# A change to a kernel

A Trainium2 kernel in raw Bass. Each change is traced through the code before it is run; then its result is given, and at the end why.

## The inputs

From the reference program:

~~~python
D_MODEL = 1024
BATCH = 1
SEQ = 512
DEPTH = 4
N_MIXERS = 3
EXPAND = 2
D_INNER = EXPAND * D_MODEL
POOL_WINDOWS = (2, 4, 8, 16)
N_POOL_GROUPS = len(POOL_WINDOWS)
POOL_GROUP = D_INNER // N_POOL_GROUPS
CONV_WIDTH = 3
N_HEADS = 16
QK_NOPE_DIM = 128
QK_ROPE_DIM = 64
V_HEAD_DIM = D_INNER // N_HEADS
Q_LORA_RANK = 384
KV_LORA_RANK = 256
MLA_IN_DIM = Q_LORA_RANK + KV_LORA_RANK + QK_ROPE_DIM + D_INNER
ATTN_SCALE = (QK_NOPE_DIM + QK_ROPE_DIM) ** -0.5
ROPE_BASE = 10000.0
Q_BLOCK = 128
NORM_EPS = 1e-6
MAX_POS_OFFSET = 1024
N_POOL = (DEPTH + 2) // 3
N_CONV = (DEPTH + 1) // 3
N_MLA = DEPTH // 3
DEPTH_2 = 1
HEAD_DIM = 64
SWA_HEADS = 4
SWA_KV_HEADS = 2
SWA_WINDOW = 128
SWA_BLOCK = 128
MOBA_HEADS = 4
MOBA_BLOCK = 256
MOBA_TOPK = 3
MOBA_QCHUNK = 64
DN_HEADS = 4
DN_HEAD_DIM = 128
DN_CONV = 4
DN_CHUNK = 64
D_FF = 2816
FFN_CONV = 3
NEG_INF = -1e30
SWA_Q = SWA_HEADS * HEAD_DIM
SWA_KV = SWA_KV_HEADS * HEAD_DIM
MOBA_W = MOBA_HEADS * HEAD_DIM
def setup_inputs(seed=0):
    out = dict(first_inputs(seed))
    for name, value in second_inputs(seed + 1).items():
        if name != "x":
            out[name + "_2"] = value
    return out
def setup_inputs(seed=0):
    import zlib
    import numpy as np
    out = dict(_drawn_inputs(seed))
    spreads = {}
    factors = {'mla_norm': 8.0,
     'mla_q_norm': 8.0,
     'mla_kv_norm': 8.0,
     'swa_sinks_2': 64.0,
     'ffn_conv_b_2': 3.436}
    for name, (base, spread) in spreads.items():
        noise = np.random.default_rng([zlib.crc32(name.encode()), seed]).standard_normal(out[name].shape)
        drawn = base * np.exp(spread * noise) if base else spread * noise
        out[name] = __import__('jax').numpy.asarray(drawn.astype(out[name].dtype))
    for name, factor in factors.items():
        out[name] = (out[name] * factor).astype(out[name].dtype)
    return out
~~~

## The kernel

This version passes the check below. Parts that the changes do not touch are left out, as marked.

~~~python
import concourse.bass as bass
import concourse.mybir as mybir
from contextlib import ExitStack
F32 = mybir.dt.float32
F32R = mybir.dt.float32r
I32 = mybir.dt.int32
ALU = mybir.AluOpType
ACT = mybir.ActivationFunctionType
AX = mybir.AxisListType
P = 128
S = 512
D = 1024
# ... lines 13 to 24 left out
LEVELS = 6
CHUNK = 64
SLOPES = [2.0 ** -(i + 1) for i in range(8)]
SLOPES_SWA, SLOPES_MOBA = SLOPES[0::2], SLOPES[1::2]
# ... lines 29 to 32 left out
PARAMS = {}
# ... lines 34 to 55 left out
class Count:
# ... lines 57 to 64 left out
        self.i, self.per, self.first = i, per, self.n
    def leave(self, times):
        assert self.n == self.first + self.per, (self.n, self.first, self.per)
        self.n, self.i = self.first + self.per * times, None
# ... lines 69 to 72 left out
        self.made = 0
    def next(self, name):
        assert self.names[self.made] == name, (self.names[self.made], name)
        self.made += 1
        return self.made
    def __getitem__(self, name):
        return self.value[name]
def mixer_order():
    order = [("dve", "ydt"), ("act", "tanh"), ("pe", "colsum"), ("act", "e1"), ("act", "ln"), ("act", "nega"),
             ("act", "sqrt"), ("dve", "beta"), ("dve", "g"), ("dve", "rc"), ("pe", "rnt"), ("dve", "rn"),
# ... lines 83 to 97 stand in the diff
    slot = 0
    for c in range(8):
        order += [("pe", ("nv", c)), ("act", ("vn", c)), ("pe", ("o", c)), ("act", ("oc", c))]
        if c < 7:
            order += [("pe", ("su", c)), ("dve", ("st", c))]
        for _ in range(4 if c < 7 else 4 + 3):
            if slot < n_blocks:
                order += [("pe", ("s", slot)), ("dve", ("mx", slot)), ("act", ("ex", slot))]
            if 1 <= slot <= n_blocks:
                order += [("dve", ("nr", slot - 1))]
            if 2 <= slot <= n_blocks + 1:
                order += [("pe", ("t", slot - 2)), ("act", ("pc", slot - 2))]
            if slot >= 3:
                order += [("pe", ("pv", slot - 3))]
                if (slot - 3) % 8 == 7:
                    order += [("act", ("mc", (slot - 3) // 8))]
# ... lines 114 to 137 left out
    per["pool1"] = per["pool0"]
    return sum(per[p] for p in phases) + RING
def program(nc, x_in, stream, params_in, consts_in, consts2_in, pos_in, out, phases):
    ctx = ExitStack()
    with ctx:
        def sb(name, shape, dt=F32, on=ctx):
            return on.enter_context(nc.sbuf_tensor(name, shape, dt))
        def sem(name):
# ... lines 146 to 158 stand in the diff
        w_stage = sb("w_stage", [P, RING, S])
        w_hi = sb("w_hi", [P, RING, S], F32R)
        w_lo = sb("w_lo", [P, RING, S], F32R)
        params = sb("params_sb", [P, NPARAMS])
        consts = sb("consts_sb", [P, NCONSTS])
        ones = sb("ones", [P, P])
        rstd = sb("rstd", [P, S])
        std = sb("std", [P, S])
# ... lines 167 to 204 left out
        vt = sb("vt", [P, 2, S], F32, over)
# ... lines 206 to 218 left out
        kf = sb("kf", [P, 4, S], F32, over)
        qf = sb("qf", [P, 4, S], F32, over)
        vf = sb("vf", [P, 4, S], F32, over)
        zc = sb("zc", [P, 4, S], F32, over)
        cpad = sb("cpad", [P, 4 + S], F32, over)
        rows = sb("rows", [P, S], F32, over)
# ... lines 225 to 229 left out
        xt = sb("xt", [P, 4, 4, P], F32, over)
# ... lines 231 to 233 left out
        vbeta = sb("vbeta", [P, 4, 4, P], F32, over)
        kdec = sb("kdec", [P, 4, 4, P], F32, over)
# ... lines 236 to 239 left out
        cy = sb("cy", [P, 2, S], F32, over)
        cols = sb("cols", [P, 4, 68], F32, over)
        rc = sb("rc", [P, 32], F32, over)
        ceg = sb("ceg", [P, 4, 4], F32, over)
        cbe = sb("cbe", [P, 4, 4], F32, over)
        ckd = sb("ckd", [P, 4, 4], F32, over)
        absy, rn = cy[:, 0, :], cy[:, 1, :]
        egl = sb("egl", [P, 4, 8], F32, over)
# ... lines 248 to 254 stand in the diff
        aux = ctx.enter_context(nc.psum_tensor("aux", [P, 4, S], F32))
        loaded = [sem("loaded0"), sem("loaded1")]
        set_up = sem("set_up")
        x_loaded = [sem(f"x_loaded{h}") for h in range(4)]
        stored = sem("stored")
        stage_free = sem("stage_free")
        hi_done = sem("hi_done")
        slot_free = sem("slot_free")
# ... lines 263 to 298 left out
        mix_pe, mix_dve, mix_act = sem("mix_pe"), sem("mix_dve"), sem("mix_act")
        order = mixer_order()
        PE_STEP, DVE_STEP, ACT_STEP = (Steps([name for eng, name in order if eng == e]) for e in ("pe", "dve", "act"))
        def banks(i):
            return proj[:, i, :] if i < BANKS else aux[:, i - BANKS, :]
        def blocks_of(ap):
            return ap.rearrange("p (b k) -> p b k", k=P)
# ... lines 306 to 312 stand in the diff
            return tile, qb, half, first * P, (qb + 1 - first) * P
        block = ctx.enter_context(nc.Block())
        def par(name, f):
            at = f + PARAMS[name]
            return params[:, bass.ds(at, 1)]
        def con(name, n=1, at=0):
            return consts[:, CONSTS[name] + at:CONSTS[name] + at + n]
# ... lines 320 to 346 left out
        def _(pool):
            pool.memset(ones[:, :], 1.0).then_inc(stage_free, RING)
            def lo(i, s):
                pool.wait_ge(hi_done, i * RING + (s + 1))
                pool.tensor_tensor(w_lo[:, s, :], w_stage[:, s, :], w_hi[:, s, :].bitcast(F32),
                                   ALU.subtract).then_inc(stage_free, 1)
# ... lines 353 to 358 left out
        def _(pe):
# ... lines 360 to 362 left out
            def products(bank, blocks, rhs, first_wait=None, hold=False):
# ... lines 364 to 368 left out
                for b in range(blocks):
# ... lines 370 to 374 left out
                    cols = slice(b % 4 * P, b % 4 * P + P)
# ... lines 376 to 378 left out
                    mm = pe.matmul(o, w_lo[:, slot, cols], hi, start=False, stop=(b == blocks - 1))
                    if (b % 4 == 3 or b == blocks - 1) and not hold:
                        mm.then_inc(slot_free, 1)
# ... lines 382 to 406 left out
            def latent_attention():
# ... lines 408 to 421 left out
                pe.matmul(aux[:, 2, :], con("fold", P), tk[:, :], start=True, stop=True).then_inc(extra_done, 1)
                pe.wait_ge(lat_done, 5)
                of_lat = lambda first: (lambda k: (lat_h[:, first + k, :], lat_l[:, first + k, :]))
                def kv_tokens():
                    pe.wait_ge(taken, tile.now(1))
                    bank, slot = tile.n % BANKS, unit.n % RING
                    for blk in range(4):
                        toks = slice(blk * P, blk * P + P)
                        o = proj[:, bank, toks]
                        for k in range(2):
                            cols = slice((2 + k) * P, (3 + k) * P)
                            pe.matmul(o, lat_h[:, 3 + k, toks], w_hi[:, slot, cols], start=(k == 0), stop=False)
                            pe.matmul(o, lat_l[:, 3 + k, toks], w_hi[:, slot, cols], start=False, stop=False)
                            mm = pe.matmul(o, lat_h[:, 3 + k, toks], w_lo[:, slot, cols], start=False, stop=(k == 1))
                    mm.then_inc(slot_free, 1)
# ... lines 437 to 449 left out
                def turn(qb):
# ... lines 451 to 453 left out
                    at = qb * (qb + 1) // 2
                    for kb in range(qb + 1):
                        mm = pe.transpose(aux[:, 3, kb * P:kb * P + P], pr[:, at + kb, :], con("ident", P))
                    mm.then_inc(turned, 1)
                def head(b, nxt, z):
# ... lines 459 to 470 left out
                    if z:
                        pe.wait_ge(og_done, heads.now())
# ... lines 473 to 480 left out
                    for qb in range(4):
                        for kb in range(qb + 1):
                            mm = pe.matmul(aux[:, 0, qb * P:qb * P + P], vt[:, b, kb * P:kb * P + P],
                                           pt[:, qb * (qb + 1) // 2 + kb, :], start=(kb == 0), stop=(kb == qb))
                    mm.then_inc(heads_done, 1)
                    heads.up()
                def first_scores(b):
                    pe.wait_ge(taken, tile.now() + BANKS)
                    scores(b, 0)
                    scores(b, 1)
                ex, tr, z_tiles, heads = Count(), Count(), Count(), Count()
                q_up(); q_up(); k_up(); kv_tokens()
                first_scores(0)
                with Rolled(pe, 7, {unit: 8, tile: 8, ex: 8, tr: 8, z_tiles: 1, heads: 2}):
                    head(0, True, False)
# ... lines 496 to 502 stand in the diff
                def spread_row(h, b, rows_of, n, row):
                    return pe.matmul(head_bank(h, b), consts[0:n, CONSTS["ident"] + row:CONSTS["ident"] + row + 1]
                                     .broadcast_to([n, P]), rows_of[0:n, :], start=True, stop=True)
                def per_block(h, b, stationary, moving, turn=False):
                    for blk in range(4):
                        o = blocks_of(head_bank(h, b))[:, blk, :]
                        if turn:
                            mm = pe.transpose(o, moving(blk), con("ident", P))
# ... lines 511 to 555 stand in the diff
            def small_columns():
                pe.wait_ge(heads_in, 24)
                pe.wait_ge(taken, tile.now() + BANKS)
                for blk in range(4):
                    for i in range(8):
                        c = blk * 8 + i
                        mm = pe.matmul(banks(0)[:, c:c + 1], squares8[:, i, blk * P:blk * P + P], ones[:, 0:1],
                                       start=True, stop=True)
                mm.then_inc(mix_pe, 1)
                PE_STEP.next("colsum")
                pe.wait_ge(mix_dve, DVE_STEP["rc"])
                for blk in range(4):
                    mm = pe.transpose(banks(1)[0:8, blk * P:blk * P + P], rc[:, blk * 8:blk * 8 + 8], con("ident", P))
                mm.then_inc(mix_pe, 1)
                PE_STEP.next("rnt")
                for blk in range(4):
                    mm = pe.transpose(banks(2)[:, blk * 68:blk * 68 + 68], rows[0:68, blk * P:blk * P + P],
                                      consts[0:68, CONSTS["ident"]:CONSTS["ident"] + 68])
                mm.then_inc(mix_pe, 1)
                PE_STEP.next("rowt")
                pe.wait_ge(mix_dve, DVE_STEP["cd"])
            def chunk(c):
                blk, r = c // 2, CHUNK * (c % 2)
                toks = slice(c * CHUNK, c * CHUNK + CHUNK)
                if c == 0:
                    pe.wait_ge(mix_act, ACT_STEP["avc", 3])
                else:
                    pe.wait_ge(mix_dve, DVE_STEP["st", c - 1])
                    pe.wait_ge(mix_act, ACT_STEP["oc", c - 1])
                for h in range(4):
                    o = banks(0)[r:r + CHUNK, h * P:h * P + P]
                    mm = pe.matmul(o, xt[:, h, blk, r:r + CHUNK], vbeta[:, h, blk, :], start=(h == 0), stop=(c == 0),
                                   skip_group_check=True)
                    if c:
                        mm = pe.matmul(o, vf[:, h, toks], state[:, h, :], start=False, stop=True,
                                       skip_group_check=True)
                mm.then_inc(mix_pe, 1)
# ... lines 593 to 597 left out
                pe.wait_ge(mix_act, ACT_STEP["vn", c])
                for h in range(4):
                    mm = pe.matmul(banks(2)[:, h * CHUNK:h * CHUNK + CHUNK], vnew[r:r + CHUNK, h * P:h * P + P],
                                   blocks_of(kf[:, h, :])[r:r + CHUNK, blk, r:r + CHUNK],
                                   start=(c == 0 and h == 0), stop=True, skip_group_check=True)
                mm.then_inc(mix_pe, 1)
                PE_STEP.next(("o", c))
                if c < 7:
                    for h in range(4):
                        mm = pe.matmul(banks(1)[:, h * P:h * P + P], kdec[r:r + CHUNK, h, blk, :],
                                       vnew[r:r + CHUNK, h * P:h * P + P], start=(h == 0), stop=True,
                                       skip_group_check=True)
                    mm.then_inc(mix_pe, 1)
                    PE_STEP.next(("su", c))
            def attend(slot):
                n = slot
                if n < 32:
                    tl, qb, half, first, w = attention_block(n)
# ... lines 616 to 618 left out
                    if n >= 2:
                        pe.wait_ge(mix_dve, DVE_STEP["mx", n - 2])
                    pe.matmul(banks(3 + n % 2)[:, 0:w], q[:, qb * P:qb * P + P], k[:, first:first + w],
                              start=True, stop=True).then_inc(mix_pe, 1)
                    PE_STEP.next(("s", n))
                n = slot - 2
                if 0 <= n < 32:
                    w = attention_block(n)[4]
                    pe.wait_ge(mix_dve, DVE_STEP["nr", n])
                    if n:
                        pe.wait_ge(mix_act, ACT_STEP["pc", n - 1])
                    for kb in range(w // P):
                        mm = pe.transpose(banks(5)[:, kb * P:kb * P + P], score_bufs[n % 3][:, kb, :], con("ident", P))
                    mm.then_inc(mix_pe, 1)
                    PE_STEP.next(("t", n))
                n = slot - 3
                if 0 <= n < 32:
                    tl, qb, half, first, w = attention_block(n)
                    head = 2 * (tl % 2) + half
                    at = 64 * (head // 2) if tl < 2 else P + 64 * head
                    if n % 8 == 0 and tl >= 2:
                        pe.wait_ge(mix_act, ACT_STEP["mc", tl - 2])
# ... lines 641 to 655 stand in the diff
                        pe.wait_ge(mix_act, ACT_STEP["avc", blk - 2])
                    for i, v in enumerate((a_kv[:, 1, :], b_v[:, 0, :], b_v[:, 1, :])):
                        mm = pe.transpose(banks(4 * (blk % 2) + 1)[:, i * P:i * P + P], v[:, blk * P:blk * P + P], con("ident", P))
                    mm.then_inc(mix_pe, 1)
                    PE_STEP.next(("av", blk))
                slot = 0
                for c in range(8):
                    chunk(c)
# ... lines 664 to 666 left out
                pe.wait_ge(mix_act, ACT_STEP["osq", 3])
                for blk in range(4):
                    for h in range(4):
                        mm = pe.matmul(banks(0)[:, blk * 4 + h:blk * 4 + h + 1], osq[:, h, blk * P:blk * P + P], ones[:, 0:1],
                                       start=True, stop=True)
                mm.then_inc(mix_pe, 1)
                PE_STEP.next("osum")
                pe.wait_ge(mix_dve, DVE_STEP["orc"])
                for blk in range(4):
                    mm = pe.transpose(banks(1)[0:4, blk * P:blk * P + P], rc[:, blk * 4:blk * 4 + 4], con("ident", P))
                mm.then_inc(mix_pe, 1)
                PE_STEP.next("ornt")
                for h in range(4):
                    pe.wait_ge(mix_dve, DVE_STEP["orn"] if h < 2 else DVE_STEP["on", h - 2])
                    pe.matmul(banks(2 + h % 2), consts[0:4, CONSTS["ident"] + h:CONSTS["ident"] + h + 1]
                              .broadcast_to([4, P]), rn[0:4, :], start=True, stop=True).then_inc(mix_pe, 1)
# ... lines 683 to 720 left out
        def _(act):
            unit, tile = Count(), Count()
            sqs, hs, stds, als, prods, silus, gates, xs = (Count() for _ in range(8))
            def his(n):
                for _ in range(n):
# ... lines 726 to 732 left out
                    act.activation(w_hi[:, u % RING, :], w_stage[:, u % RING, :], ACT.Copy).then_inc(hi_done, 1)
# ... lines 734 to 739 left out
            def residual_tile(f, gain):
                square(x[:, f, :])
                if gain:
                    act.activation(xh[:, f, :], x[:, f, :], ACT.Identity, scale=par(gain, f)).then_inc(xh_done, 1)
                    hs.up()
            def deviation():
                stds.up()
                act.wait_ge(stat_done, stds.n)
                act.activation(std[:, :], aux[:, 0, :], ACT.Sqrt, bias=con("eps"), scale=1.0 / D).then_inc(std_done, 1)
# ... lines 749 to 763 left out
            def operand(slot, wait, value):
                act.wait_ge(wait, value)
                act.activation(act_h[:, slot, :], prod[:, :], ACT.Copy).then_inc(ah_done, 1)
            def latent_attention(gain):
# ... lines 768 to 778 left out
                for bank, n in ((0, 384), (1, 256)):
# ... lines 780 to 783 left out
                    act.activation(std[:, :], aux[:, bank, :], ACT.Sqrt, bias=con("eps"), scale=1.0 / n).then_inc(std_done, 1)
                for f in range(5):
# ... lines 786 to 789 left out
                    act.activation(lat_h[:, f, :], lat[:, f, :], ACT.Identity, scale=gain_f).then_inc(lath_done, 1)
# ... lines 791 to 799 left out
                def expo(qb):
                    at, n = qb * (qb + 1) // 2, qb + 1
# ... lines 802 to 831 left out
                for k in range(IT):
                    if k == 0:
                        act.wait_ge(og_done, IT)
                    act.activation(act_h[:, k, :], og[:, k, :], ACT.Copy).then_inc(ah_done, 1)
            def hybrid_mixer():
                act.dma_start(consts2[:, :], consts2_in).then_inc(consts2_loaded, 16)
                ins = Count()
                def conv_tile(n, to, square_to=None):
# ... lines 840 to 842 left out
                    if square_to is not None:
                        act.wait_ge(heads_in, ins.now())
# ... lines 845 to 862 left out
                def made(i, name):
                    i.then_inc(mix_act, 1)
                    act.wait_ge(mix_act, ACT_STEP.next(name))
                act.wait_ge(mix_dve, DVE_STEP["ydt"])
                made(act.activation(raw[0:4, :], raw[0:4, :], ACT.Tanh, scale=0.5), "tanh")
                made(act.activation(absy[32:36, :], absy[32:36, :], ACT.Exp, scale=-1.0), "e1")
                made(act.activation(absy[32:36, :], absy[32:36, :], ACT.Ln, bias=ones[32:36, 0:1]), "ln")
                made(act.activation(nega[32:36, :], params[32:36, PARAMS["a_log"]:PARAMS["a_log"] + 1], ACT.Exp), "nega")
                act.wait_ge(mix_pe, PE_STEP["colsum"])
                made(act.activation(rc[:, :], banks(0)[:, 0:32], ACT.Sqrt, bias=con("eps")), "sqrt")
                act.wait_ge(mix_dve, DVE_STEP["cols"])
# ... lines 874 to 900 stand in the diff
                        tl, qb, half, first, w = attention_block(n)
                        s = score_rows[n % 3][:, 0:w]
                        act.wait_ge(mix_dve, DVE_STEP["mx", n])
                        e = act.activation(s, s, ACT.Exp, bias=soft[:, n % 3, 0:1], accum_out=soft[:, n % 3, 1:2])
                        if tl < 2:
                            head = PARAMS["sinks"] + 2 * tl + half
                            e = act.activation(soft[:, n % 3, 2:3], params[:, head:head + 1], ACT.Exp, bias=soft[:, n % 3, 0:1])
                        made(e, ("ex", n))
                    n = slot - 2
                    if 0 <= n < 32:
                        w = attention_block(n)[4]
                        act.wait_ge(mix_pe, PE_STEP["t", n])
                        made(act.activation(e_mat[:, n % 2, 0:w // P, :], blocks_of(banks(5)[:, 0:w]), ACT.Copy), ("pc", n))
                    n = slot - 3
                    if 0 <= n < 32 and n % 8 == 7:
                        act.wait_ge(mix_pe, PE_STEP["pv", n])
                        made(act.activation(mixed[:, n // 8, :], banks(6 + n // 8 % 2), ACT.Copy), ("mc", n // 8))
                slot = 0
                for c in range(8):
                    r = CHUNK * (c % 2)
                    act.wait_ge(mix_pe, PE_STEP["nv", c])
                    made(act.activation(vnew[r:r + CHUNK, :], banks(0)[r:r + CHUNK, :], ACT.Copy), ("vn", c))
                    act.wait_ge(mix_pe, PE_STEP["o", c])
# ... lines 924 to 930 left out
                act.wait_ge(mix_pe, PE_STEP["osum"])
                made(act.activation(rc[:, 0:16], banks(0)[:, 0:16], ACT.Sqrt, bias=con("eps"), scale=1.0 / P), "osqrt")
                act.wait_ge(mix_dve, DVE_STEP["on", 3])
                for k in range(DT):
                    act.activation(act_h[:, k, :], mixed[:, k, :], ACT.Copy).then_inc(ah_done, 1)
# ... lines 936 to 995 left out
        def _(dve):
            unit, tile, step = Count(), Count(), Count()
            sqs, hs, stds, prods, als, silus, gates, xs = (Count() for _ in range(8))
            def link(ins):
                ins.then_inc(dve_step, 1)
                dve.wait_ge(dve_step, step.up())
# ... lines 1002 to 1005 left out
            def take(ins):
                ins.then_inc(taken, 1)
                dve.wait_ge(taken, tile.up() + BANKS)
            def add_square():
                dve.wait_ge(sq_done, sqs.up())
                dve.tensor_tensor(ssum[:, :], ssum[:, :], sq[:, (sqs.n - 1) % 2, :], ALU.add).then_inc(ssum_done, 1)
                dve.wait_ge(ssum_done, sqs.now())
            def residual_tile(f, gain):
                add_square()
                if gain:
                    dve.wait_ge(xh_done, hs.up())
                    dve.scalar_tensor_tensor(xl[:, f, :], x[:, f, :], par(gain, f), xh[:, f, :].bitcast(F32),
                                             ALU.mult, ALU.subtract).then_inc(xl_done, 1)
# ... lines 1019 to 1063 left out
            def latent_attention():
# ... lines 1065 to 1119 left out
                def normal(qb):
                    at, n = qb * (qb + 1) // 2, qb + 1
                    dve.wait_ge(exp_done, en.up() + 2)
                    link(dve.reciprocal(small[:, 12 + qb:13 + qb], small[:, 8 + qb:9 + qb]))
                    dve.tensor_scalar(pr[:, at:at + n, :], pr[:, at:at + n, :], small[:, 12 + qb:13 + qb], None, ALU.mult).then_inc(probs_done, 1)
                def copy_turned(qb):
                    at, n = qb * (qb + 1) // 2, qb + 1
                    dve.wait_ge(turned, tn.up())
                    dve.tensor_copy(pt[:, at:at + n, :], aux[:, 3, 0:n * P].rearrange("p (b k) -> p b k", k=P)).then_inc(pt_done, 1)
# ... lines 1129 to 1182 left out
                for k in range(IT):
                    als.up()
                    dve.wait_ge(ah_done, als.now())
                    dve.tensor_tensor(act_l[:, k, :], og[:, k, :], act_h[:, k, :].bitcast(F32),
                                      ALU.subtract).then_inc(al_done, 1)
            def hybrid_mixer():
# ... lines 1189 to 1192 left out
                def conv_tile(n, f):
# ... lines 1194 to 1198 left out
                    for k in (1, 2, 3):
                        ins = dve.scalar_tensor_tensor(y_, cpad[:, k:k + S], par("dn_conv", f + 12 * k), y_, ALU.mult, ALU.add)
                        if k < 3:
                            link(ins)
                    ins.then_inc(conv_done, 1)
# ... lines 1204 to 1215 left out
                def made(ins, name):
                    ins.then_inc(mix_dve, 1)
                    dve.wait_ge(mix_dve, DVE_STEP.next(name))
# ... lines 1219 to 1222 left out
                dve.wait_ge(mix_act, ACT_STEP["nega"])
                made(dve.tensor_scalar(rows[0:4, :], raw[0:4, :], 0.5, 0.5, ALU.mult, ALU.add), "beta")
                link(dve.scalar_tensor_tensor(raw[32:36, :], raw[32:36, :], 0.0, absy[32:36, :], ALU.max, ALU.add))
                link(dve.tensor_scalar(raw[32:36, :], raw[32:36, :], nega[32:36, :], -1.0, ALU.mult, ALU.mult))
                link(dve.tensor_tensor_scan(rows[32:36, :], reset[32:36, :], raw[32:36, :], 0.0, ALU.mult, ALU.add))
                made(dve.tensor_copy(rows[64:68, :].rearrange("p (c k) -> p c k", k=CHUNK),
                                     rows[32:36, CHUNK - 1::CHUNK].unsqueeze(2).broadcast_to([4, 8, CHUNK])), "g")
                dve.wait_ge(mix_act, ACT_STEP["sqrt"])
                made(dve.reciprocal(rc[:, :], rc[:, :]), "rc")
                dve.wait_ge(mix_pe, PE_STEP["rnt"])
                made(dve.tensor_copy(rn[0:8, :], banks(1)[0:8, :]), "rn")
                dve.wait_ge(mix_pe, PE_STEP["rowt"])
                made(dve.tensor_copy(cols[:, :, :], banks(2)[:, 0:4 * 68].rearrange("p (b k) -> p b k", k=68)), "cols")
                dve.wait_ge(mix_act, ACT_STEP["cexp"])
                link(dve.tensor_tensor(cbe[:, :, :], cols[:, :, 0:4], ceg[:, :, :], ALU.mult))
# ... lines 1238 to 1306 stand in the diff
                        tl, qb, half, first, w = attention_block(n)
                        s = score_rows[n % 3][:, 0:w]
                        if tl < 2:
                            at, slope = CONSTS2["dist_swa"] + 2 * P - w, SLOPES_SWA[2 * tl + half]
                        else:
                            at, slope = CONSTS2["dist"] + 4 * P - w, SLOPES_MOBA[2 * (tl - 2) + half]
                        dve.wait_ge(mix_pe, PE_STEP["s", n])
                        link(dve.scalar_tensor_tensor(s, consts2[:, at:at + w], -slope, banks(3 + n % 2)[:, 0:w],
                                                      ALU.mult, ALU.add))
# ... lines 1316 to 1323 left out
                    if 0 <= n < 32:
                        tl, qb, half, first, w = attention_block(n)
                        s, k = score_rows[n % 3][:, 0:w], n % 3
                        dve.wait_ge(mix_act, ACT_STEP["ex", n])
# ... lines 1328 to 1332 left out
                for c in range(8):
                    if c < 7:
                        dve.wait_ge(mix_pe, PE_STEP["su", c])
                        for h in range(4):
                            if c:
                                ins = dve.scalar_tensor_tensor(state[:, h, :], state[:, h, :], egl[:, h, c:c + 1],
                                                               banks(1)[:, h * P:h * P + P], ALU.mult, ALU.add)
                            else:
                                ins = dve.tensor_copy(state[:, h, :], banks(1)[:, h * P:h * P + P])
# ... lines 1342 to 1345 left out
                dve.wait_ge(mix_act, ACT_STEP["osqrt"])
                made(dve.reciprocal(rc[:, 0:16], rc[:, 0:16]), "orc")
                dve.wait_ge(mix_pe, PE_STEP["ornt"])
                made(dve.tensor_copy(rn[0:4, :], banks(1)[0:4, :]), "orn")
                for h in range(4):
                    dve.wait_ge(mix_pe, PE_STEP["ob", h])
# ... lines 1352 to 1354 left out
                for k in range(DT):
                    als.up()
                    dve.wait_ge(ah_done, als.now())
                    dve.tensor_tensor(act_l[:, k, :], mixed[:, k, :], act_h[:, k, :].bitcast(F32),
                                      ALU.subtract).then_inc(al_done, 1)
# ... lines 1360 to 1368 left out
            for n, ph in enumerate(phases):
                nxt = NORM_OF[phases[n + 1]] if split_after(n) else None
                if ph.startswith("pool"):
                    link(dve.memset(upad[:, :, 0:PAD], 0.0))
                    for g, w in enumerate(WINDOWS):
                        for t in range(4):
# ... lines 1375 to 1380 left out
                            dve.scalar_tensor_tensor(prod[:, :], wsum[:, :], 1.0 / w, u[:, PAD:PAD + S],
                                                     ALU.mult, ALU.subtract).then_inc(prod_done, 1)
# ... lines 1383 to 1457 left out
    def tile(w, cols, pad=None):
# ... lines 1459 to 1546 left out
    def put(name, v, at=0):
# ... lines 1548 to 1602 left out
~~~

## The check

Each version is built for the chip and then run in the instruction-level simulator with its race detector on. The run must end, and the outputs must be finite and agree with the reference within bounds. A version can fail by a data race, a semaphore race, a deadlock, NaN or inf, wrong values, a read of memory that it has not written, or a refusal by the build. The simulator fills memory that was never written with NaN and refuses most reads of bytes that still belong to an earlier tile.

## Change 1, to the kernel above

~~~diff
--- before.py
+++ after.py
@@ -83,15 +83,16 @@
              ("pe", "rowt"), ("dve", "cols"), ("act", "cexp"), ("dve", "cd"), ("act", "ckd")]
     per_head = [("pe", "bk"), ("dve", "kf"), ("pe", "bq"), ("dve", "qf"), ("pe", "bb"), ("dve", "kb"), ("pe", "bg"),
                 ("dve", "dt"), ("act", "eg"), ("act", "egl"), ("act", "edt"), ("pe", "kt"), ("pe", "vt"),
-                ("dve", "vb"), ("dve", "kbe"), ("dve", "kd"), ("pe", "g1"), ("dve", "lt"), ("pe", "g2"),
-                ("dve", "at"), ("dve", "qd"), ("dve", "xt0"), ("pe", "x1"), ("act", "xc")]
+                ("act", "vb"), ("dve", "kbe kd"), ("pe", "g1"), ("dve", "lt xt0 e1"), ("pe", "g2"), ("dve", "at qd"),
+                ("pe", "x1"), ("act", "xc")]
     for l in range(1, LEVELS):
-        per_head += [("dve", f"e{l}"), ("pe", f"y{l}"), ("act", f"yc{l}"), ("pe", f"p{l}"), ("dve", f"xt{l}")]
+        per_head += [("pe", f"y{l}"), ("act", f"yc{l}")]
         if l < LEVELS - 1:
-            per_head += [("dve", f"x{l}")]
+            per_head += [("dve", f"e{l + 1}")]
+        per_head += [("pe", f"p{l}"), ("dve", f"xt{l}")]
     per_head += [("pe", "wt"), ("act", "nw")]
-    for pair in ((0, 1), (2, 3)):
-        order += [(e, (st, h)) for e, st in per_head for h in pair]
+    for e, steps in per_head:
+        order += [(e, (st, h)) for h in range(4) for st in steps.split()]
     for blk in range(4):
         order += [("pe", ("av", blk)), ("act", ("avc", blk))]
     n_blocks = 32
@@ -146,13 +147,13 @@
             return ctx.enter_context(nc.semaphore(name))
         x = sb("x_res", [P, DT, S])
         late = ExitStack()
-        x_mat = sb("x_mat", [P, 2, 4, P], F32, late)
-        y_mat = sb("y_mat", [P, 2, 4, P], F32, late)
-        l_mat = sb("l_mat", [P, 2, 4, P], F32, late)
-        e_mat = sb("e_mat", [P, 2, 4, P], F32, late)
-        d_mat = sb("d_mat", [P, 2, 4, P], F32, late)
-        eg = sb("eg", [P, 2, S], F32, late)
-        v_tok = sb("v_tok", [P, 4, 3 * P], F32, late)
+        x_mat = sb("x_mat", [P, 4, 4, P], F32, late)
+        y_mat = sb("y_mat", [P, 4, 4, P], F32, late)
+        l_mat = sb("l_mat", [P, 4, 4, P], F32, late)
+        e_mat = sb("e_mat", [P, 4, 4, P], F32, late)
+        d_mat = x_mat
+        eg = y_mat
+        v_tok = y_mat
         late.close()
         xh = sb("xh", [P, DT, S], F32R)
         xl = sb("xl", [P, DT, S], F32R)
@@ -248,7 +249,7 @@
         soft = sb("soft", [P, 3, 4], F32, over)
         nega = sb("nega", [P, 1], F32, over)
         over.close()
-        score_bufs = [x_mat[:, 0, :, :], x_mat[:, 1, :, :], y_mat[:, 0, :, :]]
+        score_bufs = [x_mat[:, i, :, :] for i in range(3)]
         score_rows = [b.rearrange("p b k -> p (b k)") for b in score_bufs]
         osq = squares8
         proj = ctx.enter_context(nc.psum_tensor("proj", [P, BANKS, S], F32))
@@ -306,7 +307,7 @@
         def level(l):
             return consts2[:, l * P:l * P + P].unsqueeze(1).broadcast_to([P, 4, P])
         def head_bank(h, i):
-            return banks(4 * (h % 2) + i)
+            return banks(2 * h + i)
         def attention_block(n):
             tile, qb, half = n // 8, n % 8 // 2, n % 2
             first = max(qb - 1, 0) if tile < 2 else 0
@@ -496,7 +497,7 @@
                     head(1, True, True)
                 head(0, True, False)
                 head(1, False, True)
-            def delta_heads(pair):
+            def delta_heads():
                 def made(ins, name):
                     ins.then_inc(mix_pe, 1)
                     PE_STEP.next(name)
@@ -511,45 +512,50 @@
                         else:
                             mm = pe.matmul(o, stationary(blk), moving(blk), start=True, stop=True)
                     return mm
-                for h in pair:
-                    pe.wait_ge(mix_act, ACT_STEP["nw", h - 2] if h >= 2 else ACT_STEP["ckd"])
+                heads = range(4)
+                pe.wait_ge(mix_act, ACT_STEP["ckd"])
+                for h in heads:
                     made(spread_row(h, 0, rn, 8, h), ("bk", h))
-                for h in pair:
+                for h in heads:
                     made(spread_row(h, 1, rn, 8, 4 + h), ("bq", h))
-                for h in pair:
-                    made(spread_row(h, 2, rows, 64, h), ("bb", h))
-                for h in pair:
-                    made(spread_row(h, 3, rows, 64, 32 + h), ("bg", h))
-                for h in pair:
+                for h in heads:
                     pe.wait_ge(mix_dve, DVE_STEP["kf", h])
+                    made(spread_row(h, 0, rows, 64, h), ("bb", h))
+                for h in heads:
+                    pe.wait_ge(mix_dve, DVE_STEP["qf", h])
+                    made(spread_row(h, 1, rows, 64, 32 + h), ("bg", h))
+                for h in heads:
+                    pe.wait_ge(mix_dve, DVE_STEP["kb", h])
                     made(per_block(h, 0, None, lambda blk: kf[:, h, blk * P:blk * P + P], turn=True), ("kt", h))
-                for h in pair:
-                    pe.wait_ge(mix_dve, DVE_STEP["qf", h])
+                for h in heads:
+                    pe.wait_ge(mix_act, ACT_STEP["egl", h])
                     made(per_block(h, 1, None, lambda blk: vf[:, h, blk * P:blk * P + P], turn=True), ("vt", h))
-                for h in pair:
-                    pe.wait_ge(mix_dve, DVE_STEP["kb", h])
-                    made(per_block(h, 2, lambda blk: kf[:, h, blk * P:blk * P + P],
-                                   lambda blk: e_mat[:, h % 2, blk, :]), ("g1", h))
-                for h in pair:
-                    pe.wait_ge(mix_act, ACT_STEP["egl", h])
-                    made(per_block(h, 3, lambda blk: kf[:, h, blk * P:blk * P + P],
+                for h in heads:
+                    pe.wait_ge(mix_dve, DVE_STEP["kd", h])
+                    made(per_block(h, 0, lambda blk: kf[:, h, blk * P:blk * P + P],
+                                   lambda blk: e_mat[:, h, blk, :]), ("g1", h))
+                for h in heads:
+                    pe.wait_ge(mix_act, ACT_STEP["vb", h])
+                    made(per_block(h, 1, lambda blk: kf[:, h, blk * P:blk * P + P],
                                    lambda blk: qf[:, h, blk * P:blk * P + P]), ("g2", h))
-                for h in pair:
-                    pe.wait_ge(mix_dve, DVE_STEP["xt0", h])
+                for h in heads:
+                    pe.wait_ge(mix_dve, DVE_STEP["qd", h])
                     made(per_block(h, 0, None, lambda blk: xt[:, h, blk, :], turn=True), ("x1", h))
                 for l in range(1, LEVELS):
-                    for h in pair:
-                        pe.wait_ge(mix_dve, DVE_STEP[f"e{l}", h])
-                        pe.wait_ge(mix_act, ACT_STEP["xc" if l == 1 else f"yc{l - 1}", h])
-                        made(per_block(h, 1, lambda blk: e_mat[:, h % 2, blk, :],
-                                       lambda blk: x_mat[:, h % 2, blk, :]), (f"y{l}", h))
-                    for h in pair:
+                    for h in heads:
+                        if l == 1:
+                            pe.wait_ge(mix_dve, DVE_STEP["e1", h])
+                            pe.wait_ge(mix_act, ACT_STEP["xc", h])
+                        else:
+                            pe.wait_ge(mix_dve, DVE_STEP[f"xt{l - 1}", h])
+                        made(per_block(h, 1, lambda blk: e_mat[:, h, blk, :], lambda blk: x_mat[:, h, blk, :]), (f"y{l}", h))
+                    for h in heads:
                         pe.wait_ge(mix_act, ACT_STEP[f"yc{l}", h])
-                        mm = per_block(h, 2, lambda blk: y_mat[:, h % 2, blk, :], lambda blk: xt[:, h, blk, :])
+                        mm = per_block(h, 0, lambda blk: y_mat[:, h, blk, :], lambda blk: xt[:, h, blk, :])
                         if l < LEVELS - 1:
-                            mm = per_block(h, 3, lambda blk: xt[:, h, blk, :], lambda blk: y_mat[:, h % 2, blk, :])
+                            mm = per_block(h, 1, lambda blk: xt[:, h, blk, :], lambda blk: y_mat[:, h, blk, :])
                         made(mm, (f"p{l}", h))
-                for h in pair:
+                for h in heads:
                     pe.wait_ge(mix_dve, DVE_STEP[f"xt{LEVELS - 1}", h])
                     made(per_block(h, 0, lambda blk: blocks_of(vf[:, h, :])[:, blk, :],
                                    lambda blk: xt[:, h, blk, :]), ("wt", h))
@@ -641,15 +647,14 @@
                     pe.wait_ge(mix_act, ACT_STEP["pc", n])
                     for kb in range(w // P):
                         mm = pe.matmul(banks(6 + tl % 2)[64 * half:64 * half + 64, qb * P:qb * P + P],
-                                       v_tok[:, first // P + kb, at:at + 64], e_mat[:, n % 2, kb, :],
+                                       v_tok[:, first // P + kb, at // P, at % P:at % P + 64], e_mat[:, n % 2, kb, :],
                                        start=(kb == 0), stop=(kb == w // P - 1), skip_group_check=True)
                     mm.then_inc(mix_pe, 1)
                     PE_STEP.next(("pv", n))
             def hybrid_mixer():
                 project_in(27)
                 small_columns()
-                delta_heads((0, 1))
-                delta_heads((2, 3))
+                delta_heads()
                 pe.wait_ge(mix_act, ACT_STEP["nw", 3])
                 for blk in range(4):
                     if blk >= 2:
@@ -874,27 +879,34 @@
                 made(act.activation(ceg[:, :, :], cols[:, :, 32:36], ACT.Exp), "cexp")
                 act.wait_ge(mix_dve, DVE_STEP["cd"])
                 made(act.activation(ckd[:, :, :], ckd[:, :, :], ACT.Exp), "ckd")
-                for pair in ((0, 1), (2, 3)):
-                    for h in pair:
-                        act.wait_ge(mix_dve, DVE_STEP["dt", h])
-                        made(act.activation(eg[:, h % 2, :], head_bank(h, 3), ACT.Exp), ("eg", h))
-                    for h in pair:
-                        made(act.activation(egl[:, h, :], head_bank(h, 3)[:, CHUNK - 1::CHUNK], ACT.Exp), ("egl", h))
-                    for h in pair:
-                        made(act.activation(d_mat[:, h % 2, :, :], d_mat[:, h % 2, :, :], ACT.Exp), ("edt", h))
-                    for h in pair:
-                        act.wait_ge(mix_pe, PE_STEP["x1", h])
-                        made(act.activation(x_mat[:, h % 2, :, :], blocks_of(head_bank(h, 0)), ACT.Copy), ("xc", h))
-                    for l in range(1, LEVELS):
-                        for h in pair:
-                            act.wait_ge(mix_pe, PE_STEP[f"y{l}", h])
-                            made(act.activation(y_mat[:, h % 2, :, :], blocks_of(head_bank(h, 1)), ACT.Copy), (f"yc{l}", h))
-                    for h in pair:
-                        act.wait_ge(mix_pe, PE_STEP["wt", h])
-                        made(act.activation(vf[:, h, :], head_bank(h, 0), ACT.Copy, scale=-1.0), ("nw", h))
+                heads = range(4)
+                for h in heads:
+                    act.wait_ge(mix_dve, DVE_STEP["dt", h])
+                    made(act.activation(eg[:, h, :, :], blocks_of(head_bank(h, 1)), ACT.Exp), ("eg", h))
+                for h in heads:
+                    made(act.activation(egl[:, h, :], head_bank(h, 1)[:, CHUNK - 1::CHUNK], ACT.Exp), ("egl", h))
+                for h in heads:
+                    made(act.activation(d_mat[:, h, :, :], d_mat[:, h, :, :], ACT.Exp), ("edt", h))
+                for h in heads:
+                    act.wait_ge(mix_pe, PE_STEP["vt", h])
+                    for blk in range(4):
+                        ins = act.activation(vbeta[:, h, blk, :], head_bank(h, 1)[:, blk * P:blk * P + P], ACT.Copy,
+                                             scale=cols[:, blk, h:h + 1])
+                    made(ins, ("vb", h))
+                for h in heads:
+                    act.wait_ge(mix_pe, PE_STEP["x1", h])
+                    made(act.activation(x_mat[:, h, :, :], blocks_of(head_bank(h, 0)), ACT.Copy), ("xc", h))
+                for l in range(1, LEVELS):
+                    for h in heads:
+                        act.wait_ge(mix_pe, PE_STEP[f"y{l}", h])
+                        made(act.activation(y_mat[:, h, :, :], blocks_of(head_bank(h, 1)), ACT.Copy), (f"yc{l}", h))
+                for h in heads:
+                    act.wait_ge(mix_pe, PE_STEP["wt", h])
+                    made(act.activation(vf[:, h, :], head_bank(h, 0), ACT.Copy, scale=-1.0), ("nw", h))
                 for blk in range(4):
                     act.wait_ge(mix_pe, PE_STEP["av", blk])
-                    made(act.activation(v_tok[:, blk, :], banks(4 * (blk % 2) + 1)[:, 0:3 * P], ACT.Copy), ("avc", blk))
+                    made(act.activation(v_tok[:, blk, 0:3, :], banks(4 * (blk % 2) + 1)[:, 0:3 * P].rearrange("p (b k) -> p b k", k=P),
+                                        ACT.Copy), ("avc", blk))
                 def attend(slot):
                     n = slot
                     if n < 32:
@@ -1238,69 +1250,65 @@
                 made(dve.tensor_tensor(ckd[:, :, :], cols[:, :, 64:68], cols[:, :, 32:36], ALU.subtract), "cd")
                 dve.wait_ge(consts2_loaded, 16)
                 mask_t = consts2[:, CONSTS2["mask_t"]:CONSTS2["mask_t"] + P]
-                for pair in ((0, 1), (2, 3)):
-                    for h in pair:
-                        dve.wait_ge(mix_pe, PE_STEP["bk", h])
-                        made(dve.tensor_tensor(kf[:, h, :], kf[:, h, :], head_bank(h, 0), ALU.mult), ("kf", h))
-                    for h in pair:
-                        dve.wait_ge(mix_pe, PE_STEP["bq", h])
-                        made(dve.scalar_tensor_tensor(qf[:, h, :], head_bank(h, 1), P ** -0.5, qf[:, h, :],
-                                                      ALU.mult, ALU.mult), ("qf", h))
-                    for h in pair:
-                        dve.wait_ge(mix_pe, PE_STEP["bb", h])
-                        made(dve.tensor_tensor(e_mat[:, h % 2, :, :], blocks_of(kf[:, h, :]), blocks_of(head_bank(h, 2)),
-                                               ALU.mult), ("kb", h))
-                    for h in pair:
-                        dve.wait_ge(mix_pe, PE_STEP["bg", h])
-                        for blk in range(4):
-                            ins = dve.scalar_tensor_tensor(d_mat[:, h % 2, blk, :], head_bank(h, 3)[:, blk * P:blk * P + P],
-                                                           cols[:, blk, 32 + h:33 + h], mask_t, ALU.subtract, ALU.add)
-                        made(ins, ("dt", h))
-                    for h in pair:
-                        dve.wait_ge(mix_pe, PE_STEP["vt", h])
-                        for blk in range(4):
-                            ins = dve.tensor_scalar(vbeta[:, h, blk, :], head_bank(h, 1)[:, blk * P:blk * P + P],
-                                                    cols[:, blk, h:h + 1], None, ALU.mult)
-                        made(ins, ("vb", h))
-                    for h in pair:
-                        dve.wait_ge(mix_act, ACT_STEP["ckd"])
-                        for blk in range(4):
-                            ins = dve.tensor_scalar(vf[:, h, blk * P:blk * P + P], head_bank(h, 0)[:, blk * P:blk * P + P],
-                                                    cbe[:, blk, h:h + 1], None, ALU.mult)
-                        made(ins, ("kbe", h))
-                    for h in pair:
-                        for blk in range(4):
-                            ins = dve.tensor_scalar(kdec[:, h, blk, :], head_bank(h, 0)[:, blk * P:blk * P + P],
-                                                    ckd[:, blk, h:h + 1], None, ALU.mult)
-                        made(ins, ("kd", h))
-                    for h in pair:
-                        dve.wait_ge(mix_pe, PE_STEP["g1", h])
-                        dve.wait_ge(mix_act, ACT_STEP["edt", h])
-                        made(dve.tensor_tensor(l_mat[:, h % 2, :, :], blocks_of(head_bank(h, 2)), d_mat[:, h % 2, :, :],
-                                               ALU.mult), ("lt", h))
-                    for h in pair:
-                        dve.wait_ge(mix_pe, PE_STEP["g2", h])
-                        made(dve.tensor_tensor(blocks_of(kf[:, h, :]), blocks_of(head_bank(h, 3)), d_mat[:, h % 2, :, :],
-                                               ALU.mult), ("at", h))
-                    for h in pair:
-                        made(dve.tensor_tensor(qf[:, h, :], qf[:, h, :], eg[:, h % 2, :], ALU.mult), ("qd", h))
-                    for h in pair:
-                        link(dve.tensor_tensor(xt[:, h, :, :], l_mat[:, h % 2, :, :], level(0), ALU.mult))
-                        made(dve.scalar_tensor_tensor(xt[:, h, :, :], xt[:, h, :, :], -1.0,
-                                                      con("ident", P).unsqueeze(1).broadcast_to([P, 4, P]),
-                                                      ALU.mult, ALU.add), ("xt0", h))
-                    for l in range(1, LEVELS):
-                        for h in pair:
-                            dve.wait_ge(mix_pe, PE_STEP["x1" if l == 1 else f"p{l - 1}", h])
-                            made(dve.tensor_tensor(e_mat[:, h % 2, :, :], l_mat[:, h % 2, :, :], level(l), ALU.mult), (f"e{l}", h))
-                        for h in pair:
-                            dve.wait_ge(mix_pe, PE_STEP[f"p{l}", h])
-                            made(dve.tensor_tensor(xt[:, h, :, :], xt[:, h, :, :], blocks_of(head_bank(h, 2)),
-                                                   ALU.subtract), (f"xt{l}", h))
+                heads = range(4)
+                for h in heads:
+                    dve.wait_ge(mix_pe, PE_STEP["bk", h])
+                    made(dve.tensor_tensor(kf[:, h, :], kf[:, h, :], head_bank(h, 0), ALU.mult), ("kf", h))
+                for h in heads:
+                    dve.wait_ge(mix_pe, PE_STEP["bq", h])
+                    made(dve.scalar_tensor_tensor(qf[:, h, :], head_bank(h, 1), P ** -0.5, qf[:, h, :],
+                                                  ALU.mult, ALU.mult), ("qf", h))
+                for h in heads:
+                    dve.wait_ge(mix_pe, PE_STEP["bb", h])
+                    made(dve.tensor_tensor(e_mat[:, h, :, :], blocks_of(kf[:, h, :]), blocks_of(head_bank(h, 0)),
+                                           ALU.mult), ("kb", h))
+                for h in heads:
+                    dve.wait_ge(mix_pe, PE_STEP["bg", h])
+                    for blk in range(4):
+                        ins = dve.scalar_tensor_tensor(d_mat[:, h, blk, :], head_bank(h, 1)[:, blk * P:blk * P + P],
+                                                       cols[:, blk, 32 + h:33 + h], mask_t, ALU.subtract, ALU.add)
+                    made(ins, ("dt", h))
+                for h in heads:
+                    dve.wait_ge(mix_pe, PE_STEP["kt", h])
+                    for blk in range(4):
+                        if h == 0 and blk == 0:
+                            dve.wait_ge(mix_pe, PE_STEP["vt", 3])
+                            dve.wait_ge(mix_act, ACT_STEP["ckd"])
+                        ins = dve.tensor_scalar(vf[:, h, blk * P:blk * P + P], head_bank(h, 0)[:, blk * P:blk * P + P],
+                                                cbe[:, blk, h:h + 1], None, ALU.mult)
+                    made(ins, ("kbe", h))
+                    for blk in range(4):
+                        ins = dve.tensor_scalar(kdec[:, h, blk, :], head_bank(h, 0)[:, blk * P:blk * P + P],
+                                                ckd[:, blk, h:h + 1], None, ALU.mult)
+                    made(ins, ("kd", h))
+                for h in heads:
+                    dve.wait_ge(mix_pe, PE_STEP["g1", h])
+                    dve.wait_ge(mix_act, ACT_STEP["edt", h])
+                    made(dve.tensor_tensor(l_mat[:, h, :, :], blocks_of(head_bank(h, 0)), d_mat[:, h, :, :],
+                                           ALU.mult), ("lt", h))
+                    link(dve.tensor_tensor(xt[:, h, :, :], l_mat[:, h, :, :], level(0), ALU.mult))
+                    made(dve.scalar_tensor_tensor(xt[:, h, :, :], xt[:, h, :, :], -1.0,
+                                                  con("ident", P).unsqueeze(1).broadcast_to([P, 4, P]),
+                                                  ALU.mult, ALU.add), ("xt0", h))
+                    made(dve.tensor_tensor(e_mat[:, h, :, :], l_mat[:, h, :, :], level(1), ALU.mult), ("e1", h))
+                for h in heads:
+                    dve.wait_ge(mix_pe, PE_STEP["g2", h])
+                    made(dve.tensor_tensor(blocks_of(kf[:, h, :]), blocks_of(head_bank(h, 1)), d_mat[:, h, :, :],
+                                           ALU.mult), ("at", h))
+                    made(dve.tensor_tensor(qf[:, h, :], qf[:, h, :], eg[:, h, :, :].rearrange("p b k -> p (b k)"),
+                                           ALU.mult), ("qd", h))
+                for l in range(1, LEVELS):
+                    if l < LEVELS - 1:
+                        for h in heads:
+                            dve.wait_ge(mix_pe, PE_STEP[f"y{l}", h])
+                            made(dve.tensor_tensor(e_mat[:, h, :, :], l_mat[:, h, :, :], level(l + 1), ALU.mult), (f"e{l + 1}", h))
+                    for h in heads:
+                        dve.wait_ge(mix_pe, PE_STEP[f"p{l}", h])
                         if l < LEVELS - 1:
-                            for h in pair:
-                                made(dve.tensor_tensor(x_mat[:, h % 2, :, :], x_mat[:, h % 2, :, :],
-                                                       blocks_of(head_bank(h, 3)), ALU.subtract), (f"x{l}", h))
+                            link(dve.tensor_tensor(x_mat[:, h, :, :], x_mat[:, h, :, :], blocks_of(head_bank(h, 1)),
+                                                   ALU.subtract))
+                        made(dve.tensor_tensor(xt[:, h, :, :], xt[:, h, :, :], blocks_of(head_bank(h, 0)),
+                                               ALU.subtract), (f"xt{l}", h))
                 def attend(slot):
                     n = slot
                     if n < 32:
~~~

### Trace

1. The hunks, in order.
 - `mixer_order`: step names regrouped for four heads; `vb` moves to ACT, `x{l}` goes, `e{l+1}` moves before `p{l}`.
 - Buffers: `x_mat`, `y_mat`, `l_mat`, `e_mat` become [P,4,4,P]; `d_mat` aliases `x_mat`; `eg` and `v_tok` alias `y_mat`.
 - `score_bufs` becomes `x_mat` 0..2.
 - `head_bank(h, i)` becomes `banks(2 * h + i)`.
 - PE: `delta_heads` over four heads, two banks each; `pv` indexes `v_tok` by block.
 - ACT: four-head loops, new `vb`, `avc` reshaped.
 - DVE: four-head loops, `kbe`/`kd`, `lt`/`xt0`/`e1` and `at`/`qd` interleaved, the `x_mat` update becomes a `link`.

2. Do the step lists match the emitted order? Each entry expands as head outer, split name inner.
 - DVE list: kf, qf, kb, dt (four each), kbe0 kd0 kbe1 kd1 ..., lt0 xt0,0 e1,0 ..., at0 qd0 ..., then e2 x4, xt1 x4, ..., e5, xt4, xt5. The code emits the same; e6 is excluded by `if l < LEVELS - 1` in both.
 - ACT list: eg, egl, edt, vb, xc, yc1..yc5, nw. Same in code.
 - PE list: bk, bq, bb, bg, kt, vt, g1, g2, x1, (y, p) for five levels, wt. Same. The assertion in `Steps.next` holds.

3. Space. The late tensors were 5 x 4 KiB + 4 KiB + 6 KiB = 30 KiB per partition. Now 4 x 4*4*128*4 = 4 x 8192 = 32768 bytes. `late.close()` precedes `xh` and `xl`, each DT x 512 x 4; with D = 1024 and P = 128, DT should be 8, giving 2 x 16384 = 32768. The scratch exactly covers `xh` and `xl` and reaches nothing beyond. The last readers of `xh`/`xl` are the projection matmuls, before `bk` on PE. The first late write is `kb`, after `bb`, so those reads have completed. The next phase's writes depend on the mixer's output through `mixed`, hence after the last `pv`.

4. Bank reuse at the start. Banks 0..7 serve heads 0..3. `small_columns` used banks 0, 1, 2; their readers are `sqrt`, `rn`, `cols`, all before `cd` and `ckd`. PE waits `ACT_STEP["ckd"]` before `bk`, and `ckd` waits `cd`. No earlier DVE or ACT reader of any bank survives that.

5. Two-bank sharing, head h, bank A = 2h, bank B = 2h+1.
 - A: `bk` read by kf; `bb` waits kf. `bb` read by kb; `kt` waits kb. `kt` read by kbe and kd; `g1` waits kd. `g1` read by lt; `x1` waits qd, later on DVE than lt. `x1` read by xc; PE waits xc before y1, hence before p1.
 - B: `bq` read by qf; `bg` waits qf. `bg` is read by DVE dt and then ACT eg and egl; eg waits dt, `vt` waits egl. `vt` read by vb on ACT; `g2` waits vb. `g2` read by at; x1 waited qd, which follows at.
 Could DVE dt and ACT eg collide in one bank, an error the Trainium skill's PSUM page gives for any two engines on one bank and quadrant? `act.wait_ge(mix_dve, DVE_STEP["dt", h])` separates them, and dt of h+1 is in bank B+2. Closed.

6. Does `kbe` overwrite `vf` while `vt` still transposes it? At h = 0, blk = 0, DVE waits `PE_STEP["vt", 3]`, covering all heads. `vt` 3 needs egl 3, which needs dt 3, earlier on DVE: no cycle. `kbe` also waits `ckd` for kd's scalars.

7. ACT `vb`: in PSUM, out SBUF fp32, scale a [P,1] SBUF pointer; the ScalarE page allows per-partition scales. `cols` was waited for before `cexp`. Four activations share one increment on the last; ACT is strict FIFO by the PSUM page, so the last completes last. `vbeta` is first read in `chunk`, after `avc` 3, later on ACT.

8. Rebinding: `ins = Count()` in ACT `hybrid_mixer` is overwritten by `ins = act.activation(...)` in vb. `conv_tile` closes over it through `ins.now()`. The 24 increments of `heads_in` are in before `colsum` (`pe.wait_ge(heads_in, 24)`), and vb comes after `sqrt`, which waits `colsum`. No printed use of the counter follows; lines 924 to 930 are left out.

9. Alias `d_mat`/`x_mat`. dt writes, edt rewrites (ACT waited dt h in the eg loop), lt waits edt and reads, at reads. xc writes `x_mat[:, h]` after `x1` h, which waited qd h, after at h. Closed.
 Alias `eg`/`y_mat`. eg is written by ACT; qd reads it. The wait on eg is implied by edt, later on ACT, which lt took. yc1 writes after y1 h, after x1 h, after qd h. Closed.

10. Levels, l = 1: y1 waits e1 and xc and fills B. yc1 reads B into `y_mat`. DVE e2 waits y1 h before rewriting `e_mat[h]`. p1 waits yc1, then fills A and B. DVE waits p1, updates `x_mat` from B by `link`, then `xt` from A.
 l = 3: y3 waits xt2 h, which follows e3, the `x_mat` link and both bank reads on DVE. yc3 overwrites `y_mat` after y3, after p2 in PE order with mix_pe counting both. p3 waits yc3; A was last read by xt2.
 l = 5: y5 waits xt4 with e5 issued earlier; p5 fills A only; xt5 takes no link; wt waits xt5 and reads `vf` and `xt`. nw waits wt before writing `vf`.
 Does `link` before xt lose the old x step's ordering? The later made xt covers it, since `link` waits for `dve_step`.

11. Other overwrites. e1 waits g1 h, the reader of kb in `e_mat`. at writes `kf` after g2 h; kt and g1 precede it on PE. qd writes `qf` after g2 h. xt0 reads `l_mat` after lt's `made` wait. No DVE operation has two PSUM inputs.

12. Can the level order deadlock? e2 for h = 3 needs y1 of h = 3, which needs only e1 and xc. PE p1 needs yc1 only. y2 of h = 0 needs xt1 of 0, which needs e2 of all heads and p1 of 0, all earlier on PE. Earlier: lt needs g1 x4, which need kd x4; at needs g2, which needs vb, which needs vt. No cycle.

13. Tail. `av` waits nw 3 and writes banks 1 and 5, last read by yc5. `avc` writes `v_tok[:, blk, 0:3]`, [P,3,128] from [P,3,128], over `y_mat` after p5. For `pv`, at is 0 or 64 (block 0), or 128, 192, 256, 320: blocks 1, 1, 2, 2 at offsets 0, 64. All lie within 0:3. Scores use `x_mat` 0..2, disjoint from `v_tok`, after y5; moving the third buffer off `y_mat` is what the alias requires. `e_mat[:, n % 2]` is rewritten by pc after y5. Chunk banks 0..2 and attention banks 3..7 had their last readers by nw 3 and avc.

14. No fault follows from the printed lines. The riskiest access is `kbe` writing `vf` over the `vt` transposes, closed by the wait on `PE_STEP["vt", 3]`; next is xc over `d_mat`, closed by x1's wait on qd. The residual risk is in left-out lines that use `ins` or the resized buffers. The forecast is a pass.

Verdict before the run: it passes the check (chance of passing: 88 in 100).

### Result

The version passed the check.

## Why change 1 passed

A near version failed with a data race:

~~~text
PsumBankConflict: PSUM bank conflict (core 0): DVE READ(proj) and the earlier PE WRITE(proj) both use PSUM bank 1, partitions 0-31, and nothing orders them: the earlier instruction is PE instruction #7533 and engine DVE is only synchronized with PE instructions through #7501.
Prior Instruction I-3905 :  PE Matmult out=[dt.float32@proj_set+896:[[2048, 128], [1, 128]]] in=[dt.float32@x_mat_set+384:[[2048, 128], [1, 128]], dt.float32@e_mat_set+384:[[2048, 128], [1, 128]]] start_tensor_calc=True stop_tensor_calc=True tile_size=(128, 128) tile_position=(0, 0)  update:S[mix_pe]++1
[cut]
~~~

From that version to this one:

~~~diff
--- before.py
+++ after.py
@@ -540,5 +540,5 @@
                                    lambda blk: qf[:, h, blk * P:blk * P + P]), ("g2", h))
                 for h in heads:
-                    pe.wait_ge(mix_dve, DVE_STEP["xt0", h])
+                    pe.wait_ge(mix_dve, DVE_STEP["qd", h])
                     made(per_block(h, 0, None, lambda blk: xt[:, h, blk, :], turn=True), ("x1", h))
                 for l in range(1, LEVELS):
~~~

The easiest place to break is head 0's second bank, `banks(1)`. `g2` writes it, DVE's `at` reads it, and `y1` then overwrites it. PE's printed waits for `y1` are only `e1` and `xc`, and in the DVE order `e1` precedes `at`. The ordering therefore comes from `pe.wait_ge(mix_dve, DVE_STEP["qd", h])` before `x1`: `qd` follows `at` on DVE, where `made` waits for completion, and `y1` follows `x1` on PE.

The near version waited there for `xt0`, which also precedes `at`. Its message names a PE write at `proj_set+896`, which is 512 + 384: bank 1, block 3. The operands are `x_mat` and `e_mat` at 384, so this is a `y` step of head 0, and by the count below `y1`. DVE was synchronized only through PE #7501. From `g2` of head 0 there follow 12 matmuls of `g2`, 16 transposes of `x1` and 4 matmuls of `y1`: 32, giving #7533 if each counts one. The unnamed reader is therefore likely `at` of head 0.

The rule, from the message and the PSUM page: two engines' accesses to one bank and quadrant must be ordered. The same wait also keeps `xc` from overwriting `d_mat`, now an alias of `x_mat`, before `at` reads it.

On a chip. No chip run of this version is shown, and a pass in the simulator leaves that open.

The trace in hindsight. The forecast was right. Step 5 decided it: "`g2` read by at; `x1` waited qd, which follows at" is the link that the near version lacks, and step 9 closes the alias of `d_mat` and `x_mat` with the same wait. Step 12 is false in "which needs e2 of all heads and p1 of 0, all earlier on PE": `e2` runs on DVE, and what precedes `y2` on PE is `y1` and `p1`; its finding of no cycle stands. Step 3 took DT as 8 and step 8 found no later use of `ins` without seeing the left-out lines; the pass settles both doubts for the checker. Step 14 ranked `kbe` over `vf` first, while the near run broke at the wait it placed second.

To carry over. When heads are given fewer PSUM banks and steps are merged or reordered, check for each bank that the awaited step comes after the last read of that bank in the reading engine's new order. If buffers are also aliased, check the same wait against the last read of the old contents.
